# Expert weight streaming: paired chunk loads, new ring slot order, per-pair load semaphores

A Trainium2 kernel in raw Bass, reviewed for correctness before it was run.

## The reference

~~~python
import jax, jax.numpy as jnp
from jax import lax
import numpy as np
D_MODEL = 1024
BATCH = 1
SEQ = 256
DEPTH = 1
NORM_EPS = 1e-5
GLA_HEADS = 4
GLA_DK = 128
GLA_DV = 256
GLA_GATE_RANK = 16
GLA_TAU = 16.0
GLA_CHUNK = 64
SWA_Q_HEADS = 16
SWA_KV_HEADS = 2
SWA_GROUP = SWA_Q_HEADS // SWA_KV_HEADS
SWA_HEAD_DIM = 64
SWA_WINDOW = 128
ROPE_THETA = 10000.0
N_EXPERTS = 32
TOP_K = 4
D_FF = D_MODEL
SWIGLU_LIMIT = 7.0
SWIGLU_ALPHA = 1.702
MOE_BLOCK = 256
SPLIT_SIZES = (
    GLA_HEADS * GLA_DK,
    GLA_HEADS * GLA_DK,
    GLA_HEADS * GLA_DV,
    GLA_HEADS * GLA_DV,
    GLA_GATE_RANK,
    SWA_Q_HEADS * SWA_HEAD_DIM,
    SWA_KV_HEADS * SWA_HEAD_DIM,
    SWA_KV_HEADS * SWA_HEAD_DIM,
    D_MODEL,
    D_MODEL,
)
D_IN = sum(SPLIT_SIZES)
kernel_name = "hybrid_gla_swa_sink_moe"
def rms_norm(x, g):
    xf = x.astype(jnp.float32)
    y = xf * lax.rsqrt(jnp.mean(xf * xf, axis=-1, keepdims=True) + NORM_EPS)
    return (y * g.astype(jnp.float32)).astype(x.dtype)
def rope(x, pos):
    half = x.shape[-1] // 2
    inv_freq = ROPE_THETA ** (-jnp.arange(half, dtype=jnp.float32) / half)
    ang = pos.astype(jnp.float32)[:, None] * inv_freq[None, :]
    cos = jnp.cos(ang)[None, :, None, :]
    sin = jnp.sin(ang)[None, :, None, :]
    xf = x.astype(jnp.float32)
    x1, x2 = xf[..., :half], xf[..., half:]
    return jnp.concatenate([x1 * cos - x2 * sin, x2 * cos + x1 * sin], axis=-1).astype(x.dtype)
def gla_chunked(q, k, v, log_g):
    bsz, s, h, dk = q.shape
    dv = v.shape[-1]
    c = GLA_CHUNK
    n = s // c
    def to_chunks(t):
        return t.astype(jnp.float32).reshape(bsz, n, c, h, t.shape[-1]).transpose(1, 0, 3, 2, 4)
    qc = to_chunks(q) * (GLA_DK ** -0.5)
    kc, vc, gc = to_chunks(k), to_chunks(v), to_chunks(log_g)
    causal = jnp.tril(jnp.ones((c, c), dtype=bool))
    def step(state, inp):
        q_c, k_c, v_c, g_c = inp
        b = jnp.cumsum(g_c, axis=-2)
        diff = b[..., :, None, :] - b[..., None, :, :]
        decay = jnp.exp(jnp.where(causal[:, :, None], diff, -jnp.inf))
        scores = jnp.einsum('bhtsd,bhsd->bhts', q_c[..., :, None, :] * decay, k_c)
        o = (jnp.einsum('bhts,bhsv->bhtv', scores, v_c)
             + jnp.einsum('bhtd,bhdv->bhtv', q_c * jnp.exp(b), state))
        b_last = b[..., -1:, :]
        state = (jnp.exp(b_last[..., 0, :])[..., None] * state
                 + jnp.einsum('bhsd,bhsv->bhdv', k_c * jnp.exp(b_last - b), v_c))
        return state, o
    state0 = jnp.zeros((bsz, h, dk, dv), jnp.float32)
    _, o = lax.scan(step, state0, (qc, kc, vc, gc))
    return o.transpose(1, 0, 3, 2, 4).reshape(bsz, s, h, dv)
def swa_with_sinks(q, k, v, sinks):
    bsz, s, _, d = q.shape
    w = SWA_WINDOW
    nb = s // w
    qb = q.reshape(bsz, nb, w, SWA_KV_HEADS, SWA_GROUP, d)
    def band(t):
        tb = t.reshape(bsz, nb, w, SWA_KV_HEADS, d)
        prev = jnp.pad(tb[:, :-1], ((0, 0), (1, 0), (0, 0), (0, 0), (0, 0)))
        return jnp.concatenate([prev, tb], axis=2)
    kband, vband = band(k), band(v)
    scores = jnp.einsum('bnqhgd,bnkhd->bnhgqk', qb, kband).astype(jnp.float32) * (d ** -0.5)
    blk = jnp.arange(nb)[:, None, None]
    q_pos = blk * w + jnp.arange(w)[None, :, None]
    k_pos = (blk - 1) * w + jnp.arange(2 * w)[None, None, :]
    valid = (k_pos >= 0) & (k_pos <= q_pos) & (q_pos - k_pos < w)
    scores = jnp.where(valid[None, :, None, None], scores, -jnp.inf)
    sink = sinks.astype(jnp.float32).reshape(SWA_KV_HEADS, SWA_GROUP)[None, None, :, :, None, None]
    m = jnp.maximum(jnp.max(scores, axis=-1, keepdims=True), sink)
    p = jnp.exp(scores - m)
    denom = jnp.sum(p, axis=-1, keepdims=True) + jnp.exp(sink - m)
    probs = (p / denom).astype(v.dtype)
    out = jnp.einsum('bnhgqk,bnkhd->bnqhgd', probs, vband)
    return out.reshape(bsz, s, SWA_Q_HEADS * d)
def moe_ffn(h, w_router, b_router, w_e1, b_e1, w_e2, b_e2):
    bsz, s, d = h.shape
    t = bsz * s
    hf = h.reshape(t, d)
    logits = (hf @ w_router + b_router).astype(jnp.float32)
    top_v, top_i = lax.top_k(logits, TOP_K)
    gates = jax.nn.softmax(top_v, axis=-1)
    a = t * TOP_K
    flat_e = top_i.reshape(a)
    flat_tok = jnp.repeat(jnp.arange(t, dtype=jnp.int32), TOP_K)
    flat_w = gates.reshape(a)
    order = jnp.argsort(flat_e)
    se, stok, sw = flat_e[order], flat_tok[order], flat_w[order]
    counts = jnp.bincount(flat_e, length=N_EXPERTS)
    padded = ((counts + MOE_BLOCK - 1) // MOE_BLOCK) * MOE_BLOCK
    start = jnp.cumsum(counts) - counts
    pend = jnp.cumsum(padded)
    pstart = pend - padded
    dest = pstart[se] + (jnp.arange(a, dtype=jnp.int32) - start[se])
    n_blocks = -(-a // MOE_BLOCK) + N_EXPERTS
    rows = n_blocks * MOE_BLOCK
    ptok = jnp.zeros((rows,), jnp.int32).at[dest].set(stok)
    pw = jnp.zeros((rows,), jnp.float32).at[dest].set(sw)
    block_e = jnp.minimum(
        jnp.searchsorted(pend, jnp.arange(n_blocks) * MOE_BLOCK, side='right'), N_EXPERTS - 1)
    def expert_block(args):
        tok, e = args
        xb = hf[tok]
        u = xb @ w_e1[e] + b_e1[e]
        x_glu = jnp.minimum(u[..., ::2], SWIGLU_LIMIT)
        x_lin = jnp.clip(u[..., 1::2], -SWIGLU_LIMIT, SWIGLU_LIMIT)
        act = x_glu * jax.nn.sigmoid(SWIGLU_ALPHA * x_glu) * (x_lin + 1.0)
        return act @ w_e2[e] + b_e2[e]
    ys = lax.map(expert_block, (ptok.reshape(n_blocks, MOE_BLOCK), block_e))
    ys = ys.reshape(rows, d) * pw[:, None].astype(ys.dtype)
    y = jax.ops.segment_sum(ys, ptok, num_segments=t)
    return y.reshape(bsz, s, d)
def setup_inputs(seed: int = 0) -> dict:
    key = jax.random.key(seed)
    ks = jax.random.split(key, 20)
    f32 = jnp.float32
    L = DEPTH
    def nrm(k, shape, scale):
        return jax.random.normal(k, shape, f32) * scale
    return {
        "x": nrm(ks[0], (BATCH, SEQ, D_MODEL), 1.0),
        "g_mix": 1.0 + nrm(ks[1], (L, D_MODEL), 0.02),
        "w_in": nrm(ks[2], (L, D_MODEL, D_IN), D_MODEL ** -0.5),
        "b_in": nrm(ks[3], (L, D_IN), 0.02),
        "w_gla_gate": nrm(ks[4], (L, GLA_GATE_RANK, GLA_HEADS * GLA_DK), GLA_GATE_RANK ** -0.5),
        "b_gla_gate": nrm(ks[5], (L, GLA_HEADS * GLA_DK), 0.5),
        "g_gla_head": 1.0 + nrm(ks[6], (L, GLA_DV), 0.02),
        "w_gla_out": nrm(ks[7], (L, GLA_HEADS * GLA_DV, D_MODEL), (GLA_HEADS * GLA_DV) ** -0.5),
        "sinks": nrm(ks[8], (L, SWA_Q_HEADS), 1.0),
        "w_swa_out": nrm(ks[9], (L, SWA_Q_HEADS * SWA_HEAD_DIM, D_MODEL), (SWA_Q_HEADS * SWA_HEAD_DIM) ** -0.5),
        "w_out": nrm(ks[10], (L, D_MODEL, D_MODEL), D_MODEL ** -0.5),
        "g_ffn": 1.0 + nrm(ks[11], (L, D_MODEL), 0.02),
        "w_router": nrm(ks[12], (L, D_MODEL, N_EXPERTS), D_MODEL ** -0.5),
        "b_router": nrm(ks[13], (L, N_EXPERTS), 0.01),
        "w_e1": nrm(ks[14], (L, N_EXPERTS, D_MODEL, 2 * D_FF), D_MODEL ** -0.5),
        "b_e1": nrm(ks[15], (L, N_EXPERTS, 2 * D_FF), 0.01),
        "w_e2": nrm(ks[16], (L, N_EXPERTS, D_FF, D_MODEL), D_FF ** -0.5),
        "b_e2": nrm(ks[17], (L, N_EXPERTS, D_MODEL), 0.01),
        "g_final": 1.0 + nrm(ks[18], (D_MODEL,), 0.02),
    }
def reference(x, g_mix, w_in, b_in, w_gla_gate, b_gla_gate, g_gla_head, w_gla_out, sinks,
              w_swa_out, w_out, g_ffn, w_router, b_router, w_e1, b_e1, w_e2, b_e2, g_final):
    bsz, s, _ = x.shape
    pos = jnp.arange(s, dtype=jnp.int32)
    for l in range(DEPTH):
        h = rms_norm(x, g_mix[l])
        proj = h @ w_in[l] + b_in[l]
        parts = []
        off = 0
        for size in SPLIT_SIZES:
            parts.append(proj[..., off:off + size])
            off += size
        gq, gk, gv, gr, g_lr, sq, sk, sv, gate_a, gate_b = parts
        log_g = jax.nn.log_sigmoid((g_lr @ w_gla_gate[l] + b_gla_gate[l]).astype(jnp.float32)) / GLA_TAU
        o_a = gla_chunked(gq.reshape(bsz, s, GLA_HEADS, GLA_DK),
                          gk.reshape(bsz, s, GLA_HEADS, GLA_DK),
                          gv.reshape(bsz, s, GLA_HEADS, GLA_DV),
                          log_g.reshape(bsz, s, GLA_HEADS, GLA_DK))
        o_a = o_a * lax.rsqrt(jnp.mean(o_a * o_a, axis=-1, keepdims=True) + NORM_EPS) \
            * g_gla_head[l].astype(jnp.float32)
        o_a = o_a.reshape(bsz, s, GLA_HEADS * GLA_DV).astype(x.dtype) * jax.nn.silu(gr)
        y_a = o_a @ w_gla_out[l]
        q = rope(sq.reshape(bsz, s, SWA_Q_HEADS, SWA_HEAD_DIM), pos)
        k = rope(sk.reshape(bsz, s, SWA_KV_HEADS, SWA_HEAD_DIM), pos)
        v = sv.reshape(bsz, s, SWA_KV_HEADS, SWA_HEAD_DIM)
        y_b = swa_with_sinks(q, k, v, sinks[l]) @ w_swa_out[l]
        mixed = jax.nn.sigmoid(gate_a) * y_a + jax.nn.sigmoid(gate_b) * y_b
        x = x + mixed @ w_out[l]
        x = x + moe_ffn(rms_norm(x, g_ffn[l]), w_router[l], b_router[l],
                        w_e1[l], b_e1[l], w_e2[l], b_e2[l])
    return rms_norm(x, g_final)
_drawn_inputs = setup_inputs
def setup_inputs(seed=0):
    import zlib
    import numpy as np
    out = dict(_drawn_inputs(seed))
    spreads = {}
    factors = {'g_gla_head': 3.36, 'sinks': 3.502, 'b_e1': 8.0, 'b_e2': 8.0, 'g_final': 2.907}
    for name, (base, spread) in spreads.items():
        noise = np.random.default_rng([zlib.crc32(name.encode()), seed]).standard_normal(out[name].shape)
        drawn = base * np.exp(spread * noise) if base else spread * noise
        out[name] = __import__('jax').numpy.asarray(drawn.astype(out[name].dtype))
    for name, factor in factors.items():
        out[name] = (out[name] * factor).astype(out[name].dtype)
    return out
~~~

## The kernel before

This version passed the check below.

Parts that the change does not touch are left out, as marked.

~~~python
from contextlib import ExitStack
import numpy as np
import concourse.bass as bass
from concourse import mybir
ALU = mybir.AluOpType
ACT = mybir.ActivationFunctionType
F32 = mybir.dt.float32
F32R = mybir.dt.float32r
BF16 = mybir.dt.bfloat16
U32 = mybir.dt.uint32
I32 = mybir.dt.int32
AX_X = mybir.AxisListType.X
P = 128
D = 1024
SEQ = 256
TT = SEQ // P
KT = D // P
EPS = 1e-5
GH, GDK, GDV = 4, 128, 256
TAU = 16.0
GSCALE = GDK ** -0.5
CLAMP = 38.0
RANK = 16
QH, HD = 16, 64
KVW = 256
HALF = HD // 2
QSCALE = HD ** -0.5
HG = 4
NGRP = QH // HG * TT
NEG = -1e30
NE = 32
TOPK = 4
SLOTS = 64
PASSES = SEQ // SLOTS
LIMIT = 7.0
ALPHA = 1.702
FT = D // P
BW = 512
NSLOT = 16
SLOTW = 2048
RING0 = 10
W_SLOTS = [1, 2, 4, 6, 8]
H_SLOTS = [3, 5, 7, 9]
HTL_SLOT = 0
CHW = 2 * SLOTW
NCHUNK = NSLOT // 2
CH1, CH2 = 4, 2
CH = CH1 + CH2
UNROLL = 4
EARLY = (NSLOT - RING0) // 2
EXTRA = 2
HELD = NCHUNK + EXTRA
BLOCKS = ["sq0", "sq1", "skv", "gq", "gk", "gv0", "gv1", "gr0", "gr1", "ga0", "ga1", "gb0", "gb1",
          "glao0", "glao1", "swao0", "swao1", "wo0", "wo1"]
NB = len(BLOCKS)
NU = 2 * NB
KH = KT // 2
GATES_DONE = 2 * (BLOCKS.index("gb1") + 1)
SKVW = 384
TOKEN_MAJOR = {"sq0", "sq1", "skv", "gv0", "gv1", "gr0", "gr1", "wo0", "wo1"}
BIAS_ROWS = ["sq0", "sq1", "skv", "gv0", "gv1", "gr0", "gr1"]
NPJ = 3
C_GMIX, C_BQ, C_BK, C_BGA, C_BGB, C_BGATE, C_GFFN, C_BLR = 0, 8, 12, 16, 24, 32, 36, 44
NCV = 45
R_SINK, R_HEAD, R_ROUTER = 0, 16, 272
NROW = 304
T_ID = 0
T_ONE = T_ID + P
T_SWA = T_ONE + P
T_DIAG = T_SWA + SEQ
T_COS = T_DIAG + 32
T_SIN = T_COS + TT * HALF
T_TRI = T_SIN + TT * HALF
T_IOTA = T_TRI + P
T_THR = T_IOTA + SLOTS
T_HOT = T_THR + PASSES
NTAB = T_HOT + NE
def tables():
    t = np.zeros((P, NTAB), np.float32)
    p = np.arange(P)[:, None]
    t[:, T_ID:T_ID + P] = np.eye(P)
    s = np.arange(SEQ)[None, :]
    t[:, T_SWA:T_SWA + SEQ] = np.where((s > p) & (s <= p + P), 0.0, NEG)
    t[:, T_DIAG:T_DIAG + 32] = np.arange(32)[None, :] >= p % 32
    inv = np.float32(10000.0) ** (-np.arange(HALF, dtype=np.float32) / np.float32(HALF))
    for i in range(TT):
        ang = (np.arange(P, dtype=np.float32) + np.float32(P * i))[:, None] * inv[None, :]
        t[:, T_COS + i * HALF:T_COS + (i + 1) * HALF] = np.cos(ang)
        t[:, T_SIN + i * HALF:T_SIN + (i + 1) * HALF] = np.sin(ang)
    t[:, T_TRI:T_TRI + P] = p < np.arange(P)[None, :]
    t[:, T_ONE:T_ONE + P] = 1.0
    t[:, T_IOTA:T_IOTA + SLOTS] = np.arange(SLOTS)[None, :]
    t[:, T_THR:T_THR + PASSES] = np.arange(PASSES)[None, :] * SLOTS
    t[:, T_THR] = -1.0
    t[:, T_HOT:T_HOT + NE] = np.arange(NE)[None, :] == p % NE
    return t
def program(nc, x, wblk, wskv, wgate, cv, rows, brow, tab, wrout, be1, be2, gfin, wexp, out):
    with ExitStack() as ctx:
        def sb(name, shape, dt=F32):
            return ctx.enter_context(nc.sbuf_tensor(name, shape, dt))
        def sem(name):
            return ctx.enter_context(nc.semaphore(name))
        shapes = {"HT": [P, KT, SEQ], "GV": [P, TT, D], "GR": [P, TT, D], "SQ": [P, TT, D], "SQR": [P, TT, D]}
        with ExitStack() as rounded:
            slots_R = [rounded.enter_context(nc.sbuf_tensor(f"slot{n}_R", [P, SLOTW], F32R)) for n in range(NSLOT)]
            HT_R, GV_R, GR_R, SQ_R, SQR_R = [
                rounded.enter_context(nc.sbuf_tensor(name + "_R", shape, F32R)) for name, shape in shapes.items()]
        ring = sb("ring", [P, NSLOT * SLOTW])
        EXT0 = sb("EXT0", [P, CHW])
        HT = EXT0[:, 0:SLOTW].rearrange("p (k t) -> p k t", k=KT)
        GV = EXT0[:, SLOTW:CHW].rearrange("p (i d) -> p i d", i=TT)
        GR = sb("GR", shapes["GR"])
        SQ = sb("SQ", shapes["SQ"])
        SQR = sb("SQR", shapes["SQR"])
        EXT1 = sb("EXT1", [P, CHW])
        X = EXT1[:, 0:SLOTW].rearrange("p (i d) -> p i d", i=TT)
        SIG = EXT1[:, SLOTW:SLOTW + D]
        KVRAW = EXT1[:, SLOTW + D:SLOTW + D + TT * KVW].rearrange("p (i d) -> p i d", i=TT)
        KD = EXT1[:, CHW - TT * 4 * HD:CHW].rearrange("p (i d) -> p i d", i=TT)
        KTT = sb("KTT", [P, 2, SEQ])
        PTG = sb("PTG", [P, GH, 3, P])
        BRW = sb("BRW", [P, 2, BW])
        CV = sb("CV", [P, NCV])
        ROW = sb("ROW", [P, NROW])
        TAB = sb("TAB", [P, NTAB])
        WR = sb("WR", [P, KT, NE])
        BE1 = sb("BE1", [3 * NE, 2 * D], BF16)
        SM = sb("SM", [P, 168])
        NBI = sb("NBI", [P, 1], I32)
        tail = [RING0 * SLOTW]
        def in_tail(n):
            tail[0] += n
            assert tail[0] <= NSLOT * SLOTW
            return ring[:, tail[0] - n:tail[0]]
        GQT, GKT, B, W0, W1, W2, TMP = [in_tail(GH * SEQ) for _ in range(7)]
        SS = in_tail(2 * HG * SEQ).rearrange("p (b h s) -> p b h s", b=2, h=HG)
        PTS = in_tail(2 * HG * SEQ).rearrange("p (b h s) -> p b h s", b=2, h=HG)
        WG = in_tail(GH * GDK)
        LRT = in_tail(SEQ)
# ... lines 140 to 144 left out
        S_SS, S_VAR, S_SD, S_RS = small(0, 2), small(2, 2), small(4, 2), small(6, 2)
        S_MX = [small(10 + 4 * b, 4) for b in range(2)]
        S_NM = [small(18 + 4 * b, 4) for b in range(2)]
        S_SUM = [small(26 + 4 * b, 4) for b in range(2)]
        S_DS = [small(34 + 4 * b, 4) for b in range(2)]
        S_ES = [small(42 + 4 * b, 4) for b in range(2)]
        S_DEN = [small(50 + 4 * b, 4) for b in range(2)]
        S_RD = [small(58 + 4 * b, 4) for b in range(2)]
        S_GS, S_GVAR, S_GSD, S_GRS = small(66, 8), small(74, 8), small(82, 8), small(90, 8)
        S_V8 = [small(98 + 8 * i, 8) for i in range(TT)]
        S_IF = [small(114 + 8 * i, 8) for i in range(TT)]
        S_NV = [small(130 + i, 1) for i in range(TT)]
        S_EG = [small(132 + 4 * i, 4) for i in range(TT)]
        S_ES4 = [small(140 + i, 1) for i in range(TT)]
        S_RG = [small(142 + i, 1) for i in range(TT)]
        S_GT = [small(144 + 4 * i, 4) for i in range(TT)]
        S_SQ = small(158, 4)
        S_PRE = small(162, 1)
        S_CNT, S_CMP, S_NP = small(152, 1), small(153, PASSES), small(157, 1)
        IDX = [sb(f"IDX{i}", [P, 8], U32) for i in range(TT)]
        RSR, DIAG = SIG[:, 0:SEQ], SIG[:, BW:BW + SEQ]
        def feature(t):
            return t[:].rearrange("p i d -> p (i d)").rearrange("p (k t) -> p k t", k=KT)
        def slot(s, rounded=False):
            return slots_R[s][:] if rounded else ring[:, s * SLOTW:(s + 1) * SLOTW]
        HTL, HTL_R = (slot(HTL_SLOT, r).rearrange("p (k t) -> p k t", k=KT) for r in (False, True))
        qT = feature(SQ)
# ... lines 172 to 179 left out
        RK = GRf[:, 0:TT * 129].rearrange("p (i e) -> p i e", i=TT)
        GT_ = GRf[:, 264:264 + TT * NE].rearrange("p (i e) -> p i e", i=TT)
        LG = GRf[:, 328:328 + TT * NE].rearrange("p (i e) -> p i e", i=TT)
        MK = GRf[:, 392:392 + TT * NE].rearrange("p (i e) -> p i e", i=TT)
        OH = GRf[:, 456:456 + TT * TOPK * NE].rearrange("p (i k e) -> p i k e", i=TT, k=TOPK)
        BIG = GRf[:, 712:712 + TT * NE].rearrange("p (i e) -> p i e", i=TT)
        KVf = KVRAW[:].rearrange("p i d -> p (i d)")
        OG = OH
# ... lines 188 to 192 left out
        XP = [a.bitcast(BF16).rearrange("p (i d) -> p i d", i=TT)
              for a in (SQRf[:, 0:D], SQRf[:, D:2 * D], GRf[:, D:2 * D])]
        REST = SQf.rearrange("p (i d) -> p i d", i=TT)
        XT = SQf[:, 0:512].rearrange("p (k c) -> p k c", k=KT)
        GLU, LIN, SGM = SQf[:, 512:1024], SQf[:, 1024:1536], SQf[:, 1536:2048]
        PTf = PTG[:].rearrange("p h b t -> p (h b t)")
        AT = PTf[:, 0:512]
        Y = PTf[:, 512:1024]
        SELG = PTf[:, 1024:1280].rearrange("p (i r c) -> p i r c", i=TT, r=2)
        SEL = PTf[:, 1280:1344].bitcast(BF16).rearrange("p (i c) -> p i c", i=TT)
        SELE = PTf[0:3 * NE, 1344:1376].bitcast(BF16)
        KDf = KD[:].rearrange("p i d -> p (i d)")
        KTf = KTT[:].rearrange("p g t -> p (g t)")
        MIX = [SIG[:, 0:BW], SIG[:, BW:D], KVf, KDf]
        GB = [PTf[:, 0:BW], PTf[:, BW:D], PTf[:, D:D + BW], KTf]
        SELT = BRW[:, 0, 0:SEQ]
        OUTB = GV
        PS = ctx.enter_context(nc.psum_tensor("PS", [P, 8, 512], F32))
# ... lines 211 to 231 left out
        gr_sig, gr_ready = sem("gr_sig"), sem("gr_ready")
        oat_full, oat_hi, oat_lo = sem("oat_full"), sem("oat_hi"), sem("oat_lo")
        obt_full, obt_hi, obt_lo = sem("obt_full"), sem("obt_hi"), sem("obt_lo")
        sw_s, sw_masked, sw_max, sw_exp = sem("sw_s"), sem("sw_masked"), sem("sw_max"), sem("sw_exp")
        sw_t, sw_ptA, sw_ptV, sw_o, sw_out = sem("sw_t"), sem("sw_ptA"), sem("sw_ptV"), sem("sw_o"), sem("sw_out")
        x_in1, lg_read = sem("x_in1"), sem("lg_read")
        rsf, xg_ready, out_a = sem("rsf"), sem("xg_ready"), sem("out_a")
        ht_lo_p, gr_half, be2_ready, ssqh, rp1, rp2 = (
            sem("ht_lo_p"), sem("gr_half"), sem("be2_ready"), sem("ssqh"), sem("rp1"), sem("rp2"))
        mix_ready, mix_hi, mix_lo = sem("mix_ready"), sem("mix_hi"), sem("mix_lo")
        ssq1, var1, sd1, xn_ready, xnT_full, xnT_ready, lg_full = (
            sem("ssq1"), sem("var1"), sem("sd1"), sem("xn_ready"), sem("xnT_full"), sem("xnT_ready"), sem("lg_full"))
        top_ready, eg_ready, mask_ready, rank_full, gat_ready, gatT_full, gatT_ready, np_ready = (
            sem("top_ready"), sem("eg_ready"), sem("mask_ready"), sem("rank_full"), sem("gat_ready"), sem("gatT_full"), sem("gatT_ready"), sem("np_ready"))
        slot_in = [sem(f"slot_in{s}") for s in range(NCHUNK)]
        ext_in = [sem(f"ext_in{n}") for n in range(EXTRA)]
        resid_done, cnt_read = sem("resid_done"), sem("cnt_read")
        chunk_used = sem("chunk_used")
        sel_ready, xg_full, xt_ready = sem("sel_ready"), sem("xg_full"), sem("xt_ready")
        u_read, glu_ready, sgm_ready, act_ready = sem("u_read"), sem("glu_ready"), sem("sgm_ready"), sem("act_ready")
        y_ready, at_full, at_ready = sem("y_ready"), sem("at_full"), sem("at_ready")
        selg_ready, selT_full, selT_a, selT_b = sem("selg_ready"), sem("selT_full"), sem("selT_a"), sem("selT_b")
        sele_ready, xp1, rest1, xp2, xp3, be1_ready = (
            sem("sele_ready"), sem("xp1"), sem("rest1"), sem("xp2"), sem("xp3"), sem("be1_ready"))
        moe_done, xf_ready, ssqf, varf, sdf, out_ready, out_done = (
            sem("moe_done"), sem("xf_ready"), sem("ssqf"), sem("varf"), sem("sdf"), sem("out_ready"), sem("out_done"))
        scattered = sem("scattered")
        qt_cp, selg_raw, lin_ready = sem("qt_cp"), sem("selg_raw"), sem("lin_ready")
        dve_step, act_step = sem("dve_step"), sem("act_step")
        block = ctx.enter_context(nc.Block())
        def w_slot(u):
# ... lines 263 to 265 left out
        def h_unit(u, rounded=False):
            return slot(H_SLOTS[(u - (NU - len(H_SLOTS))) % len(H_SLOTS)], rounded)[:, 0:unit_width(u)]
        def unit_width(u):
            return KH * (SKVW if BLOCKS[u // 2] == "skv" else BW)
        def by_pool(u):
            return u % 2 == 1 or u == 18
        def split_done(eng, u):
            n = sum(by_pool(m) == by_pool(u) for m in range(u + 1))
            eng.wait_ge(lo_p if by_pool(u) else lo_v, n + by_pool(u))
            if u == 0:
                eng.wait_ge(lo_p, 1)
        def landed(eng, u):
            fills = sum(w_slot(n) == w_slot(u) for n in range(u + 1))
            eng.wait_ge(unit_in[w_slot(u)], 16 * fills)
        def slot_of(c):
            s = (RING0 // 2 + c) % NCHUNK
            return s, ring[:, s * CHW:(s + 1) * CHW]
        def refill(c):
            return slot_of(c - EXTRA)
        def multiplied(eng, u):
            if u % 2 == 0:
                eng.wait_ge(first_used, u // 2 + 1)
            elif BLOCKS[u // 2] == "skv":
                eng.wait_ge(lr_full, 1)
            else:
                eng.wait_ge(pj_full[u % NPJ], u // NPJ + 1)
        def evacuated(eng, u):
            eng.wait_ge(pj_free[u % NPJ], u // NPJ + 1)
        @block.sync
        def _(sp):
            for i in range(TT):
                sp.dma_start(X[:, i, :], x[i * P:(i + 1) * P, :]).then_inc((x_in, x_in1)[i], 16)
            def bias(n):
                sp.dma_start(BRW[:, n % 2, :], brow[n:n + 1, :].partition_broadcast(P)).then_inc(bias_in[n % 2], 16)
            def first_chunk(c):
                s, dst = slot_of(c)
                if c == 0:
                    sp.wait_ge(gla_o, GH)
                    sp.wait_ge(sw_out, NGRP)
                if EARLY <= c < NCHUNK:
                    for n in (2 * s, 2 * s + 1):
                        if n in W_SLOTS:
                            multiplied(sp, NU - len(W_SLOTS) + W_SLOTS.index(n))
                        elif n in H_SLOTS:
                            multiplied(sp, NU - len(H_SLOTS) + H_SLOTS.index(n))
                sp.dma_start(dst, wexp[c]).then_inc(slot_in[s], 16)
            early = 0
            for u in range(NU):
                if u >= len(W_SLOTS):
                    multiplied(sp, u - len(W_SLOTS))
                if BLOCKS[u // 2] == "skv":
                    sp.dma_start(w_unit(u), wskv[u % 2]).then_inc(unit_in[w_slot(u)], 16)
                else:
                    sp.dma_start(w_unit(u), wblk[u - 2 * (u >= 6)]).then_inc(unit_in[w_slot(u)], 16)
                if u == 0:
                    sp.dma_start(TAB[:, T_SWA:NTAB], tab[:, T_SWA:NTAB]).then_inc(tab_in, 16)
                if u in (1, 2):
                    bias(u - 1)
                for n in range(2, len(BIAS_ROWS)):
                    last = BLOCKS.index(BIAS_ROWS[n - 2])
                    if u == 2 * last + 7:
                        evacuated(sp, 2 * last)
                        evacuated(sp, 2 * last + 1)
                        bias(n)
                if u >= GATES_DONE + 2 and (u - GATES_DONE) % 2 == 0 and early < EARLY:
                    first_chunk(early)
                    early += 1
            assert early == EARLY
            def load_body(turn, e0):
                for c in range(UNROLL * CH):
                    s, dst = refill(c)
                    sp.wait_ge(chunk_used, turn * (UNROLL * CH) + c - NCHUNK + 1)
                    sp.dma_start(dst, wexp[e0 * CH + c]).then_inc(slot_in[s], 16)
            for c in range(EARLY, NCHUNK):
                first_chunk(c)
            sp.wait_ge(lg_full, 1)
            sp.wait_ge(xp1, 2)
            sp.wait_ge(rest1, 1)
            sp.wait_ge(rp1, 1)
            sp.dma_start(EXT0[:], wexp[NCHUNK]).then_inc(ext_in[0], 16)
            sp.wait_ge(resid_done, 1)
            sp.wait_ge(ssq1, 2 * TT)
            sp.dma_start(EXT1[:], wexp[NCHUNK + 1]).then_inc(ext_in[1], 16)
            for c in range(HELD, UNROLL * CH):
                s, dst = refill(c)
                sp.wait_ge(chunk_used, c - (HELD if c < HELD + NCHUNK else NCHUNK) + 1)
                sp.dma_start(dst, wexp[c]).then_inc(slot_in[s], 16)
            with sp.Fori(1, NE // UNROLL) as i:
                load_body(i, i * UNROLL)
            sp.wait_ge(np_ready, 1)
            passes = sp.value_load(NBI[0:1, 0:1], min_val=1, max_val=PASSES)
            with sp.If(passes > 1):
                with sp.Fori(1, passes) as b:
                    with sp.Fori(0, NE // UNROLL) as i:
                        load_body(b * (NE // UNROLL) + i, i * UNROLL)
            for i in range(TT):
                sp.wait_ge(out_ready, i + 1)
                sp.dma_start(out[i * P:(i + 1) * P, BW:D], OUTB[:, i, BW:D]).then_inc(out_done, 16)
                if i == 0:
                    sp.wait_ge(out_a, 1)
                    sp.dma_start(out[0:P, 0:BW], OUTB[:, 0, 0:BW]).then_inc(out_done, 16)
            sp.wait_ge(out_done, 2 * 16 * TT)
        @block.gpsimd
        def _(pool):
# ... lines 370 to 405 left out
            nc.gpsimd.tensor_tensor(XP[2][:, 1, :], REST[:, 1, :], XP[1][:, 1, :], ALU.subtract).then_inc(rp2, 1)
            pool.wait_ge(chunk_used, HELD)
            pool.dma_start(SIG[:], gfin.partition_broadcast(P)).then_inc(gfin_in, 16)
        @block.tensor
        def _(pe):
# ... lines 411 to 432 left out
            def dense(i, hooks={}):
                name = BLOCKS[i]
                token = name in TOKEN_MAJOR
                src = {"gl": OA2, "sw": OB2, "wo": MIX2}.get(name[:2], HT2)
                w = KVW if name == "skv" else BW
                width = SKVW if name == "skv" else BW
                banks = []
                for kh in range(2):
# ... lines 441 to 443 left out
                    if name[:2] == "wo":
                        pe.wait_ge(mix_lo, 2 * (kh + 1))
                    def chain(dst, left, right):
                        for k in range(KH):
                            for a, b in ((0, 0), (1, 0), (0, 1)):
                                last = mm(dst, left(k, a), right(k, b), start=(kh == 0 and k == 0 and a + b == 0 and first),
                                          stop=(kh == 1 and k == KH - 1 and b == 1), skip_group_check=True)
                        return last
                    for half in range(2):
                        if kh == 0:
                            banks.append(pj_bank())
                        b = banks[half]
                        first = True
                        if token:
                            last = chain(bk(b, w), lambda k, p: src[p][:, KH * kh + k, half * P:(half + 1) * P],
                                         lambda k, p: ws[p][:, k * width:k * width + w])
                        else:
                            for f in range(2):
                                first = f == 0
                                c = (2 * half + f) * P
                                last = chain(PS[:, b, f * SEQ:(f + 1) * SEQ], lambda k, p: ws[p][:, k * width + c:k * width + c + P],
                                             lambda k, p: src[p][:, KH * kh + k, :])
                        if kh == 1:
                            last.then_inc(pj_full[b], 1)
                        elif half == 1 and name != "skv":
                            last.then_inc(first_used, 1)
                        if half == 1 and name == "skv":
                            first = True
                            last = chain(PS[:, 3, 0:SEQ], lambda k, p: ws[p][:, k * width + KVW:(k + 1) * width],
                                         lambda k, p: src[p][:, KH * kh + k, :])
                            last.then_inc(lr_full if kh else first_used, 1)
                        for step in hooks.get((kh, half), ()):
                            step()
# ... lines 477 to 482 left out
            def first_block():
                banks = [pj_bank(), pj_bank()]
                for u in range(2):
                    for a, b in ((0, 0), (1, 0), (0, 1)):
                        if a + b == 0:
                            pe.wait_ge(hi_ready, u + 1)
                            pe.wait_ge(ht_hi, 2 * (u + 1))
                        elif a:
                            pe.wait_ge(ht_ready, 2 * (u + 1))
                        else:
                            split_done(pe, u)
                        w = (h_unit(u, True), w_unit(u, True))[b]
                        for half in range(2):
# ... lines 496 to 499 left out
                            if b == 1 and (u or half):
                                last.then_inc(pj_full[banks[half]] if u else first_used, 1)
            first_block()
            dense(1)
# ... lines 504 to 522 left out
            def scores(n):
                i, g4 = n // (NGRP // TT), n % (NGRP // TT)
                if n == 0:
                    pe.wait_ge(qt_ready, 2)
                    pe.wait_ge(qt_cp, 2)
                    pe.wait_ge(kt_ready, 1)
                else:
                    pe.wait_ge(sw_masked, 2 * n)
                ns = (i + 1) * P
# ... lines 532 to 578 left out
            def gla_scores():
# ... lines 580 to 582 left out
                for h in range(GH):
                    w0, w1, w2 = (w[:, h * SEQ:(h + 1) * SEQ] for w in (W0, W1, W2))
                    gq, gk = GQT[:, h * SEQ:(h + 1) * SEQ], GKT[:, h * SEQ:(h + 1) * SEQ]
                    mm(PS[:, 4 + h, 0:P], w0[:, 0:P], w0[:, P:SEQ], start=True, stop=True)
                    for i in range(TT):
                        c = P + i * P
                        t0 = i * P
                        mm(PS[0:64, 4 + h, c:c + 64], w1[:, t0:t0 + 64], w1[:, t0 + 64:t0 + 128], start=True, stop=True)
                        for q in range(2):
                            s0 = t0 + 64 * q
                            mm(PS[64 * q:64 * q + 32, 4 + h, c + 64:c + 96], w2[:, s0:s0 + 32], w2[:, s0 + 32:s0 + 64],
                               start=True, stop=True)
                        for q in range(4):
# ... lines 596 to 670 left out
                              start=start, stop=stop)
                return last
            pe.wait_ge(xp3, 1)
            pe.wait_ge(rp2, 1)
            pe.wait_ge(sel_ready, 1)
            gather()
            pe.wait_ge(be1_ready, 1)
            pe.wait_ge(be2_ready, 1)
            pe.wait_ge(cnt_read, 1)
            def expert(turn, j):
                e = turn * UNROLL + j
                first = isinstance(turn, int)
                def chunk(c):
                    n = j * CH + c
                    s, data = slot_of(n) if first and n < NCHUNK else refill(n)
                    if first and n < NCHUNK:
                        pe.wait_ge(slot_in[s], 16)
                    elif first and n < HELD:
                        pe.wait_ge(ext_in[n - NCHUNK], 16)
                        data = (EXT0, EXT1)[n - NCHUNK][:]
                    else:
                        pe.wait_ge(slot_in[s], turn * 48 + 16 * ((n - EXTRA) // NCHUNK + 1))
                    return data
                pe.wait_ge(sele_ready, e + 1)
                pe.wait_ge(selT_a, e + 1)
                pe.wait_ge(selT_b, e + 1)
                for n in range(2):
                    both_halves(4 + n, SELE, BE1[:, n * D:(n + 1) * D], True, False)
                pe.wait_ge(xt_ready, e + 1)
                for c in range(CH1):
                    w = chunk(c)
                    for kk in range(2):
                        k = 2 * c + kk
                        for n in range(2):
                            last = both_halves(4 + n, XT[:, k, :], w[:, (2 * kk + n) * D:(2 * kk + n + 1) * D],
                                               False, k == KT - 1)
                    if c == 0:
                        pe.wait_ge(y_ready, e + 1)
                        for g in range(2):
                            last = mm(PS[g * SLOTS:(g + 1) * SLOTS, 6, :], SELE, BE2[:, g, :], start=True, stop=False)
                    last.then_inc(chunk_used, 1)
                pe.wait_ge(sel_ready, e + 2)
                gather()
# ... lines 714 to 725 left out
                for c in range(CH2):
                    w = chunk(CH1 + c)
                    for kk in range(4):
                        f = 4 * c + kk
                        o = (2 * (f % 4) + f // 4) * SLOTS
                        last = both_halves(6, AT[:, o:o + SLOTS], w[:, kk * D:(kk + 1) * D],
                                           False, f == FT - 1)
                    last.then_inc(chunk_used, 1)
            for j in range(UNROLL):
                expert(0, j)
            pe.wait_ge(np_ready, 1)
            passes = pe.value_load(NBI[0:1, 0:1], min_val=1, max_val=PASSES)
            with pe.Fori(1, passes * (NE // UNROLL)) as turn:
                for j in range(UNROLL):
                    expert(turn, j)
            total = passes * NE
            pe.wait_ge(y_ready, total + 1)
# ... lines 743 to 747 left out
        def _(act):
# ... lines 749 to 782 left out
            fn(LRT[0:RANK, :], PS[0:RANK, 3, 0:SEQ], ACT.Identity, bias=col(C_BLR, p=RANK)).then_inc(lr_ready, 1)
            def feature_major(i, dst, c, func):
                for half in range(2):
                    u = 2 * i + half
                    act.wait_ge(pj_full[u % NPJ], u // NPJ + 1)
                    for f in range(2):
                        n = 2 * half + f
                        last = fn(dst[half][:, f * SEQ:(f + 1) * SEQ], PS[:, u % NPJ, f * SEQ:(f + 1) * SEQ], func,
                                  bias=col(c + n))
                    last.then_inc(pj_free[u % NPJ], 1)
# ... lines 793 to 841 left out
            for n in range(NGRP + 1):
# ... lines 843 to 849 left out
                if n >= 5:
                    gr_sigmoid(n + 9)
            def high_t(dst, full, done):
                for a in range(4):
                    act.wait_ge(full, a + 1)
                    fn(dst[:, 2 * a:2 * a + 2, :], PS[:, 4 + a, :].rearrange("p (k t) -> p k t", k=2), ACT.Copy).then_inc(done, 1)
            act.wait_ge(gr_ready, 4)
            feature_major(9, MIX[0:2], C_BGA, ACT.Sigmoid)
# ... lines 858 to 907 left out
            with act.Fori(0, passes) as b:
                with act.Fori(0, NE) as e:
# ... lines 910 to 916 left out
                    fn(SELT[0:SLOTS, :], PS[0:SLOTS, 5, 0:SEQ], ACT.Copy).then_inc(selT_a, 1)
                    act.wait_ge(chunk_used, done * CH + CH)
                    fn(Y, bk(6), ACT.Copy).then_inc(y_ready, 1)
            preload(ACT.Sqrt)
# ... lines 921 to 941 left out
        def _(dve):
# ... lines 943 to 979 left out
            rest(4)
            def bias_part(part, dst, raw, base, done):
                places = [dst[(base + n) % 3 * NE:((base + n) % 3 + 1) * NE] for n in range(3)]
                if part == 2:
                    v.tensor_copy(places[0], raw).then_inc(done, 1)
                else:
                    link(v.tensor_copy(places[0], raw))
                    link(v.tensor_copy(places[2 - part], places[0]))
                    link(v.tensor_tensor(raw, raw, places[0], ALU.subtract))
            def biases(part):
# ... lines 990 to 992 left out
                bias_part(part, BE2, BE2R, 1, be2_ready)
            def token_major(u, dst, w, done=None):
                i = u // 2
                n = BIAS_ROWS.index(BLOCKS[i])
                dve.wait_ge(bias_in[n % 2], 16 * (n // 2 + 1))
                dve.wait_ge(pj_full[u % NPJ], u // NPJ + 1)
                v.tensor_tensor(dst, bk(u % NPJ, w), BRW[:, n % 2, 0:w], ALU.add).then_inc(pj_free[u % NPJ], 1)
            cos = TAB[:, T_COS:T_COS + TT * HALF].rearrange("p (i d) -> p i d", i=TT)
            sin = TAB[:, T_SIN:T_SIN + TT * HALF].rearrange("p (i d) -> p i d", i=TT)
            def rotate(src, dst, n, i, done):
                t1 = SIG[:, 0:n * HALF].rearrange("p (h d) -> p h d", h=n)
                t2 = SIG[:, BW:BW + n * HALF].rearrange("p (h d) -> p h d", h=n)
# ... lines 1005 to 1091 left out
            def swa_mask(n):
                i, g4 = n // (NGRP // TT), n % (NGRP // TT)
                q, ns = n % 2, (i + 1) * P
                dve.wait_ge(sw_s, n + 1)
                m = (mask[:, P:SEQ] if i == 0 else mask).unsqueeze(1).broadcast_to([P, 2, ns])
                for a in range(2):
                    last = v.scalar_tensor_tensor(SS[:, q, 2 * a:2 * a + 2, 0:ns],
# ... lines 1099 to 1126 left out
            DECAY_SLOTS = [2, 3, 5, 7]
            for n in range(NGRP + 2):
                u = 10 + n
                evac = u % 2 == 1 and u < 18
                if evac:
                    dst, c = (GV, (u - 10) // 2 * BW) if u < 14 else (GR, (u - 14) // 2 * BW)
                    token_major(u - 1, dst[:, 0, c:c + BW], BW)
                if n - 2 >= 0:
                    swa_out(n - 2)
# ... lines 1136 to 1139 left out
                if evac:
                    token_major(u, dst[:, 1, c:c + BW], BW)
                if not by_pool(n + 13):
                    rest(n + 13)
                if n in DECAY_SLOTS:
                    decay_products(DECAY_SLOTS.index(n))
            def rest_t(pair, full, done):
                dve.wait_ge(full, 4)
                for a in range(4):
                    hi = pair[0][:, 2 * a:2 * a + 2, :].bitcast(F32)
                    if done is obt_lo:
                        dve.wait_ge(obt_hi, a + 1)
                    else:
                        dve.wait_ge(oat_hi, a + 1)
                    v.tensor_tensor(pair[1][:, 2 * a:2 * a + 2, :], PS[:, 4 + a, :].rearrange("p (k t) -> p k t", k=2), hi,
                                    ALU.subtract).then_inc(done, 1)
            rest_t(OB2, obt_full, obt_lo)
# ... lines 1157 to 1301 left out
            with dve.Fori(0, passes) as b:
                with dve.Fori(0, NE) as e:
                    done = b * NE + e
                    dve.wait_ge(chunk_used, done * CH + 1)
                    v.tensor_tensor(SEL, iota, spread(RK[:, :, bass.ds(done + 1, 1)]), ALU.is_equal).then_inc(sel_ready, 1)
                    v.tensor_tensor(SELG, iota2, spread2(RK[:, :, bass.ds(done, 1)]), ALU.is_equal).then_inc(selg_raw, 1)
                    v.tensor_copy(SELE, hot(bass.ds(T_HOT + (e + 1) % NE, 1))).then_inc(sele_ready, 1)
                    dve.wait_ge(selg_raw, done + 1)
                    v.tensor_tensor(SELG, SELG, spread2(GT_[:, :, bass.ds(e, 1)]), ALU.mult).then_inc(selg_ready, 1)
                    dve.wait_ge(chunk_used, done * CH + CH1)
                    dve.wait_ge(act_ready, done + 1)
                    v.tensor_scalar(GLU, bk(4), LIMIT, None, ALU.min).then_inc(glu_ready, 1)
# ... lines 1314 to 1340 left out
def kernel(**inputs):
    import concourse.bacc as bacc
    from concourse.bass_utils import run_bass_kernel_spmd
    f = {k: np.asarray(a) for k, a in inputs.items()}
    x = f["x"].reshape(SEQ, D)
    w_in, b_in = f["w_in"][0], f["b_in"][0]
    at = {}
# ... lines 1348 to 1352 left out
    def units(w):
        return w.reshape(2, KH, P, -1).transpose(0, 2, 1, 3).reshape(2, P, -1)
    def columns(name):
        if name[:2] in ("gl", "sw", "wo"):
            w = f[{"gl": "w_gla_out", "sw": "w_swa_out", "wo": "w_out"}[name[:2]]][0]
            n = int(name[-1]) * BW
            return w[:, n:n + BW]
        n = at[name[:2]] + (int(name[2]) * BW if len(name) > 2 else 0)
        return w_in[:, n:n + BW]
    def feature_columns(a):
        return a.reshape(-1, P).T
    s0 = at["sk"]
    lr0 = at["lr"]
    cv = np.zeros((P, NCV), np.float32)
    for c, a in ((C_GMIX, f["g_mix"][0]), (C_BQ, b_in[at["gq"]:at["gq"] + 512]), (C_BK, b_in[at["gk"]:at["gk"] + 512]),
                 (C_BGA, b_in[at["ga"]:at["ga"] + D]), (C_BGB, b_in[at["gb"]:at["gb"] + D]),
                 (C_BGATE, f["b_gla_gate"][0]), (C_GFFN, f["g_ffn"][0])):
        cv[:, c:c + a.size // P] = feature_columns(a)
    cv[0:RANK, C_BLR] = b_in[lr0:lr0 + RANK]
    brow = np.zeros((len(BIAS_ROWS), BW), np.float32)
    for n, name in enumerate(BIAS_ROWS):
        if name == "skv":
            brow[n, 0:KVW] = b_in[s0:s0 + KVW]
        else:
            c = at[name[:2]] + int(name[2]) * BW
            brow[n] = b_in[c:c + BW]
    sinks = f["sinks"][0].reshape(QH // HG, 2, 2).transpose(0, 2, 1).reshape(-1)
    rows = np.concatenate([sinks, f["g_gla_head"][0], f["b_router"][0]])[None, :]
    w1 = f["w_e1"][0].reshape(NE, CH1, 2, P, D, 2).transpose(0, 1, 3, 2, 5, 4).reshape(NE, CH1, P, CHW)
    w2 = f["w_e2"][0].reshape(NE, CH2, 4, P, D).transpose(0, 1, 3, 2, 4).reshape(NE, CH2, P, CHW)
    arrays = {
        "x": x,
        "wblk": np.concatenate([units(columns(n)) for n in BLOCKS if n != "skv"]),
        "wskv": units(np.concatenate([w_in[:, s0:s0 + KVW], w_in[:, lr0:lr0 + RANK],
                                      np.zeros((D, SKVW - KVW - RANK), np.float32)], axis=1)),
        "wgate": f["w_gla_gate"][0],
        "cv": cv,
        "rows": rows,
        "brow": brow,
        "tab": tables(),
        "wrout": f["w_router"][0].reshape(KT, P, NE).transpose(1, 0, 2),
        "be1": f["b_e1"][0].reshape(NE, D, 2).transpose(0, 2, 1).reshape(NE, 2 * D),
        "be2": f["b_e2"][0],
        "gfin": f["g_final"][None, :],
        "wexp": np.concatenate([w1, w2], axis=1).reshape(NE * CH, P, CHW),
    }
    arrays = {k: np.ascontiguousarray(a) for k, a in arrays.items()}
    nc = bacc.Bacc("TRN2", target_bir_lowering=False, num_devices=1)
    args = [nc.dram_tensor(k, a.shape, F32, kind="ExternalInput").ap() for k, a in arrays.items()]
    out = nc.dram_tensor("out", (SEQ, D), F32, kind="ExternalOutput").ap()
    program(nc, *args, out)
    res = run_bass_kernel_spmd(nc, [arrays], core_ids=[0])
    return res.results[0]["out"].reshape(1, SEQ, D)
~~~

## The change

The change streams the MoE expert weights with fewer and larger DMAs. The host packs two consecutive chunks side by side in `wexp`, and `SLOT_ORDER` places chunks 2q and 2q+1 in adjacent ring slots. From turn 1 on, one DMA can therefore fill a whole pair of first-layer chunks, while the second-layer pair still arrives as two halves so that each half starts once its own slot is free. One `pair_in` semaphore per slot pair replaces the per-slot semaphores in the steady state, and the preload order is rearranged to suit the new slots.

~~~diff
--- before.py
+++ after.py
@@ -49,8 +49,13 @@
 UNROLL = 4
 EARLY = (NSLOT - RING0) // 2
 EXTRA = 2
 HELD = NCHUNK + EXTRA
+SLOT_ORDER = [6, 7, 4, 5, 0, 1, 2, 3]
+EARLY_CHUNKS = [0, 1, 3]
+LATE_CHUNKS = [4, 5, 6, 7, 2]
+PAIRS = CH // 2
+TURN_PAIRS = UNROLL * PAIRS
 BLOCKS = ["sq0", "sq1", "skv", "gq", "gk", "gv0", "gv1", "gr0", "gr1", "ga0", "ga1", "gb0", "gb1",
           "glao0", "glao1", "swao0", "swao1", "wo0", "wo1"]
 NB = len(BLOCKS)
 NU = 2 * NB
@@ -243,8 +248,9 @@
             sem("ssq1"), sem("var1"), sem("sd1"), sem("xn_ready"), sem("xnT_full"), sem("xnT_ready"), sem("lg_full"))
         top_ready, eg_ready, mask_ready, rank_full, gat_ready, gatT_full, gatT_ready, np_ready = (
             sem("top_ready"), sem("eg_ready"), sem("mask_ready"), sem("rank_full"), sem("gat_ready"), sem("gatT_full"), sem("gatT_ready"), sem("np_ready"))
         slot_in = [sem(f"slot_in{s}") for s in range(NCHUNK)]
+        pair_in = [sem(f"pair_in{p}") for p in range(NCHUNK // 2)]
         ext_in = [sem(f"ext_in{n}") for n in range(EXTRA)]
         resid_done, cnt_read = sem("resid_done"), sem("cnt_read")
         chunk_used = sem("chunk_used")
         sel_ready, xg_full, xt_ready = sem("sel_ready"), sem("xg_full"), sem("xt_ready")
@@ -277,10 +283,16 @@
         def landed(eng, u):
             fills = sum(w_slot(n) == w_slot(u) for n in range(u + 1))
             eng.wait_ge(unit_in[w_slot(u)], 16 * fills)
         def slot_of(c):
-            s = (RING0 // 2 + c) % NCHUNK
+            s = SLOT_ORDER[c % NCHUNK]
             return s, ring[:, s * CHW:(s + 1) * CHW]
+        def chunk_in(c):
+            return wexp[c // 2, :, (c % 2) * CHW:(c % 2 + 1) * CHW]
+        def pair_at(q):
+            return SLOT_ORDER[(2 * q - EXTRA) % NCHUNK] // 2
+        def pair_count(q):
+            return sum(16 if m % PAIRS < CH1 // 2 else 32 for m in range(q) if pair_at(m) == pair_at(q))
         def refill(c):
             return slot_of(c - EXTRA)
         def multiplied(eng, u):
             if u % 2 == 0:
@@ -301,15 +313,15 @@
                 s, dst = slot_of(c)
                 if c == 0:
                     sp.wait_ge(gla_o, GH)
                     sp.wait_ge(sw_out, NGRP)
-                if EARLY <= c < NCHUNK:
+                if s < RING0 // 2:
                     for n in (2 * s, 2 * s + 1):
                         if n in W_SLOTS:
                             multiplied(sp, NU - len(W_SLOTS) + W_SLOTS.index(n))
                         elif n in H_SLOTS:
                             multiplied(sp, NU - len(H_SLOTS) + H_SLOTS.index(n))
-                sp.dma_start(dst, wexp[c]).then_inc(slot_in[s], 16)
+                sp.dma_start(dst, chunk_in(c)).then_inc(slot_in[s], 16)
             early = 0
             for u in range(NU):
                 if u >= len(W_SLOTS):
                     multiplied(sp, u - len(W_SLOTS))
@@ -327,30 +339,38 @@
                         evacuated(sp, 2 * last)
                         evacuated(sp, 2 * last + 1)
                         bias(n)
                 if u >= GATES_DONE + 2 and (u - GATES_DONE) % 2 == 0 and early < EARLY:
-                    first_chunk(early)
+                    first_chunk(EARLY_CHUNKS[early])
                     early += 1
             assert early == EARLY
             def load_body(turn, e0):
-                for c in range(UNROLL * CH):
-                    s, dst = refill(c)
-                    sp.wait_ge(chunk_used, turn * (UNROLL * CH) + c - NCHUNK + 1)
-                    sp.dma_start(dst, wexp[e0 * CH + c]).then_inc(slot_in[s], 16)
-            for c in range(EARLY, NCHUNK):
+                for q in range(TURN_PAIRS):
+                    p = pair_at(q)
+                    pair = wexp[e0 * PAIRS + q]
+                    used = turn * (UNROLL * CH) + 2 * q - NCHUNK
+                    if q % PAIRS < CH1 // 2:
+                        sp.wait_ge(chunk_used, used + 2)
+                        sp.dma_start(ring[:, 2 * p * CHW:(2 * p + 2) * CHW], pair).then_inc(pair_in[p], 16)
+                    else:
+                        for h in range(2):
+                            sp.wait_ge(chunk_used, used + h + 1)
+                            sp.dma_start(ring[:, (2 * p + h) * CHW:(2 * p + h + 1) * CHW],
+                                         pair[:, h * CHW:(h + 1) * CHW]).then_inc(pair_in[p], 16)
+            for c in LATE_CHUNKS:
                 first_chunk(c)
             sp.wait_ge(lg_full, 1)
             sp.wait_ge(xp1, 2)
             sp.wait_ge(rest1, 1)
             sp.wait_ge(rp1, 1)
-            sp.dma_start(EXT0[:], wexp[NCHUNK]).then_inc(ext_in[0], 16)
+            sp.dma_start(EXT0[:], chunk_in(NCHUNK)).then_inc(ext_in[0], 16)
             sp.wait_ge(resid_done, 1)
             sp.wait_ge(ssq1, 2 * TT)
-            sp.dma_start(EXT1[:], wexp[NCHUNK + 1]).then_inc(ext_in[1], 16)
+            sp.dma_start(EXT1[:], chunk_in(NCHUNK + 1)).then_inc(ext_in[1], 16)
             for c in range(HELD, UNROLL * CH):
                 s, dst = refill(c)
                 sp.wait_ge(chunk_used, c - (HELD if c < HELD + NCHUNK else NCHUNK) + 1)
-                sp.dma_start(dst, wexp[c]).then_inc(slot_in[s], 16)
+                sp.dma_start(dst, chunk_in(c)).then_inc(slot_in[s], 16)
             with sp.Fori(1, NE // UNROLL) as i:
                 load_body(i, i * UNROLL)
             sp.wait_ge(np_ready, 1)
             passes = sp.value_load(NBI[0:1, 0:1], min_val=1, max_val=PASSES)
@@ -682,15 +702,19 @@
                 first = isinstance(turn, int)
                 def chunk(c):
                     n = j * CH + c
                     s, data = slot_of(n) if first and n < NCHUNK else refill(n)
+                    q = n // 2
                     if first and n < NCHUNK:
                         pe.wait_ge(slot_in[s], 16)
                     elif first and n < HELD:
                         pe.wait_ge(ext_in[n - NCHUNK], 16)
                         data = (EXT0, EXT1)[n - NCHUNK][:]
+                    elif first:
+                        pe.wait_ge(slot_in[s], 16 * ((n - EXTRA) // NCHUNK + 1))
                     else:
-                        pe.wait_ge(slot_in[s], turn * 48 + 16 * ((n - EXTRA) // NCHUNK + 1))
+                        done = 32 if c == CH - 1 else 16
+                        pe.wait_ge(pair_in[s // 2], turn * 64 - 64 + pair_count(q) + done)
                     return data
                 pe.wait_ge(sele_ready, e + 1)
                 pe.wait_ge(selT_a, e + 1)
                 pe.wait_ge(selT_b, e + 1)
@@ -1393,9 +1417,10 @@
         "wrout": f["w_router"][0].reshape(KT, P, NE).transpose(1, 0, 2),
         "be1": f["b_e1"][0].reshape(NE, D, 2).transpose(0, 2, 1).reshape(NE, 2 * D),
         "be2": f["b_e2"][0],
         "gfin": f["g_final"][None, :],
-        "wexp": np.concatenate([w1, w2], axis=1).reshape(NE * CH, P, CHW),
+        "wexp": np.concatenate([w1, w2], axis=1).reshape(NE * PAIRS, 2, P, CHW).transpose(0, 2, 1, 3).reshape(
+            NE * PAIRS, P, 2 * CHW),
     }
     arrays = {k: np.ascontiguousarray(a) for k, a in arrays.items()}
     nc = bacc.Bacc("TRN2", target_bir_lowering=False, num_devices=1)
     args = [nc.dram_tensor(k, a.shape, F32, kind="ExternalInput").ap() for k, a in arrays.items()]
~~~

## The check

The check is the build for the chip, then a run in the instruction-level simulator with its race detector on. The run must end, and the outputs must be finite and agree with the reference within bounds. The ways it can end:

A. it passes
B. a data race: two accesses to the same memory (SBUF, PSUM or DRAM) that nothing orders, a PSUM bank conflict among them
C. a semaphore race: a wait that different increments can meet, or an increment or clear that is not ordered with a wait and can change what the wait sees
D. deadlock or hang: instructions wait on each other for ever, whether the build finds the cycle, the simulator stops, or the run times out
E. NaN or inf turns up in an output or on the way
F. wrong values: finite, but they differ from the reference by more than the check allows
G. a read of memory that was never written or still holds another tile's data, or an access out of bounds
H. the build refuses the kernel: no space, an operand or instruction that the hardware rules do not allow, or a check of the builder such as low-precision accumulation
I. the chip stops the program with an error

## The review, before the run

**Layout (safe).** `wexp` becomes `[NE*PAIRS, P, 2*CHW]`, with chunk 2r+h in columns `h*CHW` onward. `chunk_in(c)` and `pair[:, h*CHW:(h+1)*CHW]` both agree with that. `SLOT_ORDER` has 6, 4, 0, 2 at its even positions, each followed by its successor. `refill(2q)` and `refill(2q+1)` are therefore slots 2p and 2p+1 with p = `pair_at(q)`, and a whole-pair destination is `[P, 8192]` inside the ring.

**Preload (mostly safe).**
- Chunks 0, 1, 3 go to slots 6, 7, 5, all in the tail. Chunk 0 still comes first and waits on `gla_o` and `sw_out`.
- Slots 6 and 7 are now written one step earlier (u=28 and u=30). That is harmless unless hidden code uses W1, W2, TMP, SS, PTS, WG or LRT after those waits.
- Chunks 4, 5, 6, 7, 2 go to slots 0 to 4. `if s < RING0 // 2` gives each the same `multiplied` waits as before; chunk 2 in slot 4 waits for unit 37.

**Turn 0 (safe).** Chunks 10–17 reuse the slots of chunks 0–7, and chunks 18–23 those of chunks 10–15. The `chunk_used` thresholds c-9 and c-7 match. PE waits of 16, 32 and 48 on `slot_in[s]` match the fills, and each fill of a slot is issued only after the previous one was consumed.

**Steady-state counts (arithmetic right).** `pair_at` for q=0..11 repeats 1, 3, 2, 0, so each p occurs three times per turn.
- p=1 has q=0, 4, 8, worth 16+16+32.
- p=3 has 16+32+16.
- p=2 has 32+16+16.
- p=0 has 16+16+32.

Each sums to 64, which matches `turn * 64 - 64 + pair_count(q) + done`. Turn 1, q=0 waits for `chunk_used >= 18`, and slots 2 and 3 then hold the consumed chunks 16 and 17.

**Write after read, deadlock (safe).** Whole pairs wait for `used + 2`, halves for `used + h + 1`. All of these are uses of chunks seven or eight earlier, so no cycle arises. The extra passes use the same formulas with a running turn.

**Order of increments on `pair_in` (least trusted).** Whole pairs are clean: the next fill of p is issued only after at least the first chunk of the previous fill was used, and PE waits for that fill before using it, so its sixteen increments cannot mix with others. The split pair (q%3 == 2) is different. SP issues two DMAs that both do `.then_inc(pair_in[p], 16)`. Between them stands only `sp.wait_ge(chunk_used, used + h + 1)`, which speaks of the old contents of the slots. It says nothing of the first half having landed.

Take turn 1, q=2, p=2.
- The first half (chunk 4, slot 4) goes out at `chunk_used >= 21`.
- The second half (chunk 5, slot 5) goes out at 22.
- PE needs chunk 4 only when 28 chunks have been used, so both DMAs can be in flight together.
- For c=4 PE waits `pair_in[2] >= 0 + 0 + 16`. For c=5 it waits for 32.

The wait for 16 can be met by the second half's increments, or by a mixture, while slot 4 is still being written. Both DMAs leave on the SP queue, but that does not help. The Trainium skill's DMA page (DMA: Bandwidth & Descriptors) says completion is not FIFO per issuing engine, and that two in-flight DMAs sharing a semaphore let an intermediate wait pass early. The wait for 32 is sound; the wait for 16 is not.

The old code kept one `slot_in` per slot, so it never had two loads in flight behind an intermediate wait. The other in-flight loads visible here likewise use separate semaphores (`(x_in, x_in1)[i]`, `ext_in[n]`), and `out_done` is waited on only for its full total. The pattern recurs in every expert from turn 1 on. If the simulator finishes same-queue DMAs in order, the numbers would be right, but the race detector should still object to the wait. The change passes only if the detector treats one queue's DMAs as ordered.

**Numerics.** Unchanged.

Chances: A 24%, B 7%, C 61%, D 2%, E 1%, F 2%, G 1%, H 2%, I 0%.

Forecast: C

## The result

The version failed with a semaphore race.

~~~text
SemaphoreRace: PE (I-3232) waits for semaphore $215 pair_in2 >= 16, which can be met by SP (I-236) (incremented it to 16) and also by SP (I-244) (incremented it to 32): on hardware the wait may pass after either.
~~~

## The repair

A later version passed the same check. Against the failing version:

~~~diff
--- before.py
+++ after.py
@@ -284,20 +284,22 @@
             fills = sum(w_slot(n) == w_slot(u) for n in range(u + 1))
             eng.wait_ge(unit_in[w_slot(u)], 16 * fills)
         def slot_of(c):
             s = SLOT_ORDER[c % NCHUNK]
             return s, ring[:, s * CHW:(s + 1) * CHW]
         def chunk_in(c):
             return wexp[c // 2, :, (c % 2) * CHW:(c % 2 + 1) * CHW]
         def pair_at(q):
             return SLOT_ORDER[(2 * q - EXTRA) % NCHUNK] // 2
+        def first_fills(s):
+            return 1 + sum(slot_of(c - EXTRA)[0] == s for c in range(HELD, UNROLL * CH))
         def pair_count(q):
-            return sum(16 if m % PAIRS < CH1 // 2 else 32 for m in range(q) if pair_at(m) == pair_at(q))
+            return sum(m % PAIRS < CH1 // 2 and pair_at(m) == pair_at(q) for m in range(q))
         def refill(c):
             return slot_of(c - EXTRA)
         def multiplied(eng, u):
             if u % 2 == 0:
                 eng.wait_ge(first_used, u // 2 + 1)
             elif BLOCKS[u // 2] == "skv":
                 eng.wait_ge(lr_full, 1)
             else:
                 eng.wait_ge(pj_full[u % NPJ], u // NPJ + 1)
@@ -349,19 +351,19 @@
                     pair = wexp[e0 * PAIRS + q]
                     used = turn * (UNROLL * CH) + 2 * q - NCHUNK
                     if q % PAIRS < CH1 // 2:
                         sp.wait_ge(chunk_used, used + 2)
                         sp.dma_start(ring[:, 2 * p * CHW:(2 * p + 2) * CHW], pair).then_inc(pair_in[p], 16)
                     else:
                         for h in range(2):
                             sp.wait_ge(chunk_used, used + h + 1)
                             sp.dma_start(ring[:, (2 * p + h) * CHW:(2 * p + h + 1) * CHW],
-                                         pair[:, h * CHW:(h + 1) * CHW]).then_inc(pair_in[p], 16)
+                                         pair[:, h * CHW:(h + 1) * CHW]).then_inc(slot_in[2 * p + h], 16)
             for c in LATE_CHUNKS:
                 first_chunk(c)
             sp.wait_ge(lg_full, 1)
             sp.wait_ge(xp1, 2)
             sp.wait_ge(rest1, 1)
             sp.wait_ge(rp1, 1)
             sp.dma_start(EXT0[:], chunk_in(NCHUNK)).then_inc(ext_in[0], 16)
             sp.wait_ge(resid_done, 1)
             sp.wait_ge(ssq1, 2 * TT)
@@ -705,21 +707,22 @@
                     s, data = slot_of(n) if first and n < NCHUNK else refill(n)
                     q = n // 2
                     if first and n < NCHUNK:
                         pe.wait_ge(slot_in[s], 16)
                     elif first and n < HELD:
                         pe.wait_ge(ext_in[n - NCHUNK], 16)
                         data = (EXT0, EXT1)[n - NCHUNK][:]
                     elif first:
                         pe.wait_ge(slot_in[s], 16 * ((n - EXTRA) // NCHUNK + 1))
+                    elif c < CH1:
+                        pe.wait_ge(pair_in[s // 2], turn * 32 - 32 + 16 * (pair_count(q) + 1))
                     else:
-                        done = 32 if c == CH - 1 else 16
-                        pe.wait_ge(pair_in[s // 2], turn * 64 - 64 + pair_count(q) + done)
+                        pe.wait_ge(slot_in[s], turn * 16 + 16 * first_fills(s))
                     return data
                 pe.wait_ge(sele_ready, e + 1)
                 pe.wait_ge(selT_a, e + 1)
                 pe.wait_ge(selT_b, e + 1)
                 for n in range(2):
                     both_halves(4 + n, SELE, BE1[:, n * D:(n + 1) * D], True, False)
                 pe.wait_ge(xt_ready, e + 1)
                 for c in range(CH1):
                     w = chunk(c)
~~~

## Which parts matter

Each of these was run through the same check:

- only the part of the repair at lines 293 to 294 (from `def pair_count(q):`) of the failing version: failed with a semaphore race, as before
- only the part of the repair at lines 358 to 358 (from `pair[:, h * CHW:(h + 1) * CHW]).then_inc(pair_in[p], 16)`) of the failing version: deadlocked ("DeadlockException: Deadlock detected! / simulate(): machine quiescent with 38 timeline(s) still parked — deadlock: /   core 0 I-3232: parked on DeviceAcquire { device: Engine { engine: PE, component: WAIT_STAGE }, role: OTHER, parts: DeviceParts { mask: 65535, mode: 0 } }")
- the repair without its part at lines 358 to 358 (from `pair[:, h * CHW:(h + 1) * CHW]).then_inc(pair_in[p], 16)`) of the failing version: deadlocked ("DeadlockException: Deadlock detected! / simulate(): machine quiescent with 41 timeline(s) still parked — deadlock: /   core 0 I-3236: parked on DeviceAcquire { device: Engine { engine: PE, component: WAIT_STAGE }, role: OTHER, parts: DeviceParts { mask: 65535, mode: 0 } }")
- the repair without its part at lines 714 to 716 (from `else:`) of the failing version: deadlocked ("DeadlockException: Deadlock detected! / simulate(): machine quiescent with 38 timeline(s) still parked — deadlock: /   core 0 I-3232: parked on DeviceAcquire { device: Engine { engine: PE, component: WAIT_STAGE }, role: OTHER, parts: DeviceParts { mask: 65535, mode: 0 } }")

## Why

The fault lies in the split pair, where `q % PAIRS` is 2. In `load_body` SP issues two DMAs, and both count on the same semaphore: `pair[:, h * CHW:(h + 1) * CHW]).then_inc(pair_in[p], 16)`. Only `sp.wait_ge(chunk_used, used + h + 1)` stands between them. That wait speaks of the slots' old contents and says nothing of the first half having landed.

PE waits for an intermediate value of that semaphore: `done = 32 if c == CH - 1 else 16`, then `pe.wait_ge(pair_in[s // 2], turn * 64 - 64 + pair_count(q) + done)`.

The message can be counted out.
- `pair_at(2)` is `SLOT_ORDER[2] // 2`, which is 2. `pair_count(2)` is 0.
- In turn 1, chunk 4 waits for `pair_in2` >= 64 - 64 + 0 + 16 = 16. No other wait on `pair_in2` has that value.
- The first half is issued at `chunk_used` >= 21 and the second at >= 22. PE reaches chunk 4 when 28 chunks have been used.
- Both halves may therefore be in flight before the wait. One raises the count to 16 and the other to 32. These are the two SP increments the tool names.

The wait for 32 on chunk 5 needs both halves complete. The next fill of that pair (q=6) needs `chunk_used` >= 30, so nothing else can reach the wait for 32.

The repair gives each half its own semaphore, `slot_in[2 * p + h]`. `pair_in` then counts whole pairs only. PE follows with two waits.
- Whole pairs: `turn * 32 - 32 + 16 * (pair_count(q) + 1)`. Each pair is filled whole twice per turn, and the new `pair_count` counts those fills.
- Halves: `turn * 16 + 16 * first_fills(s)`. Turn 0 fills slots 2 and 3 twice and the other slots three times. Each later turn adds one split fill per slot.

On each `slot_in` and `pair_in` semaphore the next fill is now issued only after PE has used the previous one. The race is cured, not hidden: each wait covers exactly one DMA.

The part runs show that the producer and consumer edits must go together.
- The `pair_count` part alone fails as before, because `pair_count(2)` is still 0 and both halves still raise `pair_in2`.
- With the SP line alone, PE stops at its chunk 4 wait in turn 1, before its use of chunks 28 and 29 is counted. SP has issued q=2 to q=5, and the next step that raises `pair_in2` is q=6, which needs `chunk_used` >= 30. PE waits for that fill while SP waits for PE at 28. The repair without its new PE waits stops at the same instruction, I-3232, by the same arithmetic.
- In the repair without the SP line, PE waits for `slot_in[4]` >= 16 + 48 = 64. Turn 0 left it at 48, and nothing raises it again.

The repair without the `pair_count` part was not run. The same hunk adds `first_fills`, which the new PE waits call, so leaving it out whole would leave that name undefined. Even with `first_fills` kept, by the arithmetic the old function returns 16, 32 or 48 for the later whole pairs of a turn, where the new formula expects counts of fills, so those waits would ask for too much.

The paired `wexp` layout, `SLOT_ORDER`, `EARLY_CHUNKS`, `LATE_CHUNKS` and the turn 0 waits are untouched by the repair, so they are not the cause. No run shows whether the simulated numbers would have been right.

## On a chip

Yes, it could do harm. The Trainium skill's page "DMA: Bandwidth & Descriptors" says a DMA's sixteen increments come from engines that finish independently, and reports stale partitions on trn2 when two DMAs in flight shared a semaphore; here fast engines could post for both halves while a slow one still owes data for the first, so PE would multiply with old weights in some partitions. No chip run is shown, and since the first half is issued about seven chunks before its use, how often this would strike is not known.

## The review in hindsight

The forecast was right, and the review named the exact wait. The deciding step was asking what separates the two halves and finding that `sp.wait_ge(chunk_used, used + h + 1)` "says nothing of the first half having landed". It then set the issue points, 21 and 22, against PE's need at 28, and computed the value 16 for `pair_in[2]`. That matches the semaphore and both increments in the message.

The review also separated the unsound wait for 16 from the sound wait for 32. It cleared the whole pairs by showing that their next fill follows consumption, and the repair keeps `pair_in` for exactly those fills.

One statement is looser than the skill page allows. "The wait for 16 can be met by the second half's increments, or by a mixture" treats the two cases alike. The page says each engine's increment lands only after that engine's earlier writes. If both halves use all sixteen engines, a full set of second-half increments would imply that the first half had landed. The harmful case on a chip is the mixture. This does not affect the forecast, since the tool objects to either increment being able to meet the wait.

## What to carry to other kernels

When several loads are moved onto one shared semaphore, list for each wait every DMA that can be in flight at that point and count on that semaphore. Where none of them is issued only after an earlier one is known to have landed, a wait for less than the count reached when all of those have landed is not to be taken as proof that any particular one of them has landed, even when all come from one queue and the totals per turn add up. Change the increments and every wait formula together, because either side alone deadlocked here.
